# A change to a kernel

A Trainium2 kernel in raw Bass. Each change is traced through the code before it is run; then its result is given, and at the end why.

## The inputs

From the reference program:

~~~python
D_MODEL = 2048
BATCH = 1
SEQ = 512
DEPTH = 1
N_MIXERS = 3
HEAD_DIM = 64
N_HEADS = D_MODEL // HEAD_DIM
BRANCH = N_HEADS * HEAD_DIM
N_KV_A = N_HEADS // 8
KV_A = N_KV_A * HEAD_DIM
WINDOW = 128
BLOCK = 128
NORM_EPS = 1e-6
NEG = -1e30
A_COLS = BRANCH + 2 * KV_A + BRANCH
B_COLS = 4 * BRANCH
C_COLS = 4 * BRANCH + N_HEADS
DEPTH_2 = 2
MEM_TOKENS = 256
EPS = 1e-6
ROPE_THETA = 10000.0
Q_BLOCK = 128
MLA_HEADS = D_MODEL // 256
QK_NOPE_DIM = 128
QK_ROPE_DIM = 64
QK_HEAD_DIM = QK_NOPE_DIM + QK_ROPE_DIM
V_HEAD_DIM = 128
Q_LORA_RANK = D_MODEL // 4
KV_LORA_RANK = D_MODEL // 8
MLA_WIDTH = MLA_HEADS * V_HEAD_DIM
CONV_WIDTH = D_MODEL // 4
CONV_K = 3
MEM_HEADS = 4
MEM_HEAD_DIM = D_MODEL // 16
MEM_WIDTH = MEM_HEADS * MEM_HEAD_DIM
MIX_WIDTH = MLA_WIDTH + CONV_WIDTH + MEM_WIDTH
IN_SPLITS = (Q_LORA_RANK, KV_LORA_RANK, QK_ROPE_DIM, CONV_WIDTH, CONV_WIDTH, CONV_WIDTH, MEM_WIDTH, MIX_WIDTH)
_drawn_inputs = setup_inputs
def setup_inputs(seed=0):
    out = dict(first_inputs(seed))
    for name, value in second_inputs(seed + 1).items():
        if name != "x":
            out[name + "_2"] = value
    return out
def setup_inputs(seed=0):
    import zlib
    import numpy as np
    out = dict(_drawn_inputs(seed))
    spreads = {}
    factors = {'q_norm_g_2': 8.0, 'kv_norm_g_2': 8.0, 'mem_norm_g_2': 8.0, 'post_norm_g_2': 3.068}
    for name, (base, spread) in spreads.items():
        noise = np.random.default_rng([zlib.crc32(name.encode()), seed]).standard_normal(out[name].shape)
        drawn = base * np.exp(spread * noise) if base else spread * noise
        out[name] = __import__('jax').numpy.asarray(drawn.astype(out[name].dtype))
    for name, factor in factors.items():
        out[name] = (out[name] * factor).astype(out[name].dtype)
    return out
~~~

## The kernel

This version passes the check below. Parts that the changes do not touch are left out, as marked.

~~~python
def build(nc, xT, memT, mem, pos, gains, gain_row, sinks, consts, window, w1, w2, out):
    from contextlib import ExitStack
    import numpy as np
    import concourse.bass as bass
    from concourse import mybir
    F32, F32R, I32 = mybir.dt.float32, mybir.dt.float32r, mybir.dt.int32
    ACT = mybir.ActivationFunctionType
    ALU = mybir.AluOpType
    AX = mybir.AxisListType
    P = 128
    D, S, MEM = 2048, 512, 256
    KT, TB, MB = D // P, S // P, MEM // P
    EPS = 1e-6
    CW = KT * P
# ... lines 15 to 18 left out
    LAYERS, MLA, MH, CT = 2, 8, 4, 4
# ... lines 20 to 24 left out
    QRT, KVRT = 4, 2
    HALVED = len(KEYS) + MLA // 2
    QW = (2 * P, P)
    UK = [QRT * w for w in QW]
    UV = UK[0] + KVRT * P
    HW = (UV + KVRT * 2 * P, UK[1] + KVRT * P)
# ... lines 31 to 33 left out
    PRE, QG, KVG, TAP = 0, 16, 20, 22
    IDENT, ONES, SLOPE, FREQ, PHASE, SIGN, C_COLS = 0, 128, 256, 288, 289, 290, 291
# ... lines 36 to 52 left out
    A, B = PAIRS - 2, PAIRS - 1
    q_a, q_b, z_a, z_b = chunk1(PAIR1, A), chunk1(PAIR1 + 1, A), chunk1(PAIR1, B), chunk1(PAIR1 + 1, B)
    wo_first = chunk1(PAIR1 + 2, B)
    X_PARTS = (slice(0, 2), slice(2, 4), slice(4, 8), slice(8, 12), slice(12, 16))
    FIRST = (slice(0, 512), slice(512, 1024), slice(1024, 2048))
# ... lines 58 to 63 stand in the diff
    T1 = QUADS * 2 * SEEN * BLK
    ODD = KT // 2
    HT = 2
    CG = D // 512
    XR = 3
# ... lines 69 to 71 left out
    EARLY, AHEAD = 5, 7
    SPLIT_AT = (0, 1, 3, 4, 6, 7, 9, 10)
    def sq_no(l, which):
        return l * SQ_LAYER + (0, KT, 2 * KT, 2 * KT + QRT, SQ_LAYER)[which - 2]
    def loads_of(l, w):
# ... lines 77 to 82 stand in the diff
    ctx = ExitStack()
    with ctx:
        free = [(nc.sbuf_base + 63) // 64 * 64]
        def sb(name, cols, dt=F32, at=None):
            if at is None:
                at = free[0]
                free[0] += (cols * 4 + 63) // 64 * 64
            return nc.alloc_sbuf_tensor_at(name, [P, cols], dt, offset=at)
# ... lines 91 to 98 left out
        m1 = m0 + 4 * KT * MEM
# ... lines 100 to 102 left out
        cst, ones_r = sb("cst", C_COLS), sb("ones_r", P, F32R, at=c0 + 4 * ONES)
# ... lines 104 to 106 left out
        zt0 = free[0]
        zt, posi = sb("zt", S, at=zt0), sb("posi", S, I32, at=zt0)
        kr_hi = sb("kr_hi", S, F32R)
        r_mem = sb("r_mem", MEM)
        qr = sb("qr", S, F32R, at=free[0])
        sqacc, sq = sb("sqacc", S), sb("sq", 2 * S)
        turns = sb("turns", S, I32, at=free[0])
        dg = sb("dg", S)
# ... lines 115 to 121 stand in the diff
        win = sb("win", TB * 256, at=m1 + 12288)
        memrow1 = sb("memrow1", D, at=m1 + 2048)
        memrow0, sqx = sb("memrow0", D, at=a0 + 8192), sb("sqx", 4 * S, at=a0)
        kt = sb("kt", 2 * S, at=a0)
        x_rows, x_piece = sb("x_rows", TB * D, at=m0), [sb(f"x_piece{n}", 4 * S, at=a0 + 8192 * n) for n in range(2)]
        prob_m = sb("prob_m", TB * MEM, at=m0 + 12288)
        qn_lo, kn_lo = sb("qn_lo", S, F32R, at=m0 + 12288), sb("kn_lo", S, F32R, at=m0 + 14336)
        qn_hi, kn_hi = sb("qn_hi", S, F32R, at=m1), sb("kn_hi", S, F32R, at=m1 + 2048)
        pt2, pt2_low = sb("pt2", TB * S, at=m0 + 12288), sb("pt2_low", TB * S, F32R, at=m0 + 12288)
        l_lo = sb("l_lo", (QRT + KVRT) * S, F32R, at=m1 + 4096)
# ... lines 132 to 137 left out
        qacc, rxx = sb("qacc", S, at=a0 + 4096), sb("rxx", S, at=m1)
        qm_hi, qm_lo = sb("qm_hi", S, F32R, at=m1), sb("qm_lo", S, F32R, at=m1 + 2048)
# ... lines 140 to 151 left out
        ms, r, nt, half = st[:, 0:4], st[:, 4:8], st[:, 8:12], st[:, 12:16]
        mx, nm, ls, es, rl = (st[:, 16 + 8 * i:24 + 8 * i] for i in range(5))
        ss, r_rows = st[:, 56:58], st[:, 58:62]
        ssq, tot = st[:, 80:96], st[:, 96:100]
        r_sq, r_scale, r_minus = (st[:, 64 + 4 * i:68 + 4 * i] for i in range(3))
        acc = [ctx.enter_context(nc.psum_tensor(f"acc{s}", [P, 512], F32)) for s in range(2)]
        ov = [ctx.enter_context(nc.psum_tensor(f"ov{s}", [P, 512], F32)) for s in range(2)]
        sc = ctx.enter_context(nc.psum_tensor("sc", [P, 2048], F32))
        def bank(b, n=512, off=0):
            return sc[:, 512 * b + off:512 * b + off + n]
        def tile(t, n=S):
            return slice(t * n, (t + 1) * n) if isinstance(t, int) else bass.ds(t * n, n)
        last_sums = [[bank(b) for b in range(TB)], (acc[0][:, :], ov[1][:, :], acc[1][:, :], ov[0][:, :])]
        def last_at(cg, b):
            return last_sums[cg % 2][b]
        def keys_half(x, n):
            return x[:, :].rearrange("p (c x) -> p c x", c=2 * QUADS)[:, :, n * P:(n + 1) * P]
        def row_part(b, n):
            return slice(b * D + n * 512, b * D + (n + 1) * 512)
# ... lines 171 to 177 left out
        def sem(name):
            return ctx.enter_context(nc.semaphore(name))
        loaded = [sem("loaded0"), sem("loaded1")]
        consts_in, pos_in, gains_in, window_in = (sem(f"{n}_in") for n in ("consts", "pos", "gains", "window"))
        x_in = [sem(f"x_in{c}") for c in range(len(X_PARTS))]
        first_in = [[sem(f"first_in{s}{n}") for n in range(2)] for s in range(2)]
        hi_first, lo_first = ([sem(f"{n}0"), sem(f"{n}1")] for n in ("hi_first", "lo_first"))
        memrows_in, memory_in, residual_in = sem("memrows_in"), sem("memory_in"), [sem(f"residual_in{n}") for n in range(XR)]
        x_last_in = [sem(f"x_last_in{c}") for c in range(4)]
        x_stored, stored_first, stored, out_stored = (sem(f"{n}_stored") for n in ("x", "residual_first", "residual", "out"))
        waited = sem("waited")
        hi_done, lo_done, chunk_done, hi_half = sem("hi_done"), sem("lo_done"), sem("chunk_done"), sem("hi_half")
        evacuated = [sem("evacuated0"), sem("evacuated1")]
        squared, added, sums_done, ms_done, rs_done = (
            sem(n) for n in ("squared", "added", "sums_done", "ms_done", "rs_done"))
        x_squared, x_added = sem("x_squared"), sem("x_added")
        diag_done, r_done, norm_link, half_set = (sem(n) for n in ("diag_done", "r_done", "norm_link", "half_set"))
        h_hi_done, h_even, h_odd, h_done = (sem(n) for n in ("h_hi_done", "h_even", "h_odd", "h_done"))
        y_hi_done, y_done, h_half_read = sem("y_hi_done"), sem("y_done"), sem("h_half_read")
        mem_ss, r_mem_done = sem("mem_ss"), sem("r_mem_done")
        m_normed, m_hi_done, m_done, mk_in = (sem(n) for n in ("m_normed", "m_hi_done", "m_done", "mk_in"))
        scaled, x_new = sem("scaled"), sem("x_new")
        row_done, row_squared, row_scaled, row_link, row_ready = (
            sem(n) for n in ("row_done", "row_squared", "row_scaled", "row_link", "row_ready"))
# ... lines 202 to 207 stand in the diff
        turned1, pt1_out, pt1_in, values1, tanh1, y1 = (
            sem(n) for n in ("turned1", "pt1_out", "pt1_in", "values1", "tanh1", "y1"))
        lat_normed, lat_hi_done, lat_done = sem("lat_normed"), sem("lat_hi_done"), sem("lat_done")
        mkv_hi_done, mkv_lo_done, qm_hi_done, ptm_hi_done = (sem(n) for n in ("mkv_hi_done", "mkv_lo_done", "qm_hi_done", "ptm_hi_done"))
        kr_link, kr_hi_done, conv_link, u_pad = (sem(n) for n in ("kr_link", "kr_hi_done", "conv_link", "u_pad"))
        scores_m, soft_m_link, shift_m, exp_m, probs_m, turned_m, ptm_done, values_m, om_done = (
            sem(n) for n in ("scores_m", "soft_m_link", "shift_m", "exp_m", "probs_m", "turned_m", "ptm_done", "values_m", "om_done"))
        qk_hi_done, rot_link, qr_hi_done, qk_done, v_done = (sem(n) for n in ("qk_hi_done", "rot_link", "qr_hi_done", "qk_done", "v_done"))
        v_first_lo, v_second_hi, v_second_lo = sem("v_first_lo"), sem("v_second_hi"), sem("v_second_lo")
        scores2, soft2_link, shift2, exp2 = (sem(n) for n in ("scores2", "soft2_link", "shift2", "exp2"))
        turned2, pt2_out, pt2_in, pt2_hi, pt2_lo, values2, tanh2, gate_b, y_a, y_b = (
            sem(n) for n in ("turned2", "pt2_out", "pt2_in", "pt2_hi", "pt2_lo", "values2", "tanh2", "gate_b", "y_a", "y_b"))
# ... lines 220 to 222 left out
        def _(sp):
            sp.dma_start(gn[:, :], gains).then_inc(gains_in, 16)
            def load(c, src, width=CW):
                if c.back is not None:
                    sp.wait_ge(lo_done, c.n + (1 - c.back))
                sp.dma_start(raw[c.slot][:, 0:width], src).then_inc(loaded[c.slot], 16)
            def load_x(c):
                part = slice(X_PARTS[c].start * S, X_PARTS[c].stop * S)
                sp.dma_start(g[:, part], xT[:, part]).then_inc(x_in[c], 16)
# ... lines 232 to 247 left out
            sp.dma_start(snk[:, :], sinks.partition_broadcast(P)).then_inc(window_in, 16)
# ... lines 249 to 251 left out
            def move_first(i):
                for par in range(2):
                    sp.wait_ge(turned1, i * 2 + (par + 1))
                    to, src = (x.rearrange("p (a n x) -> p a n x", a=QUADS, n=2)[:, :, par, :] for x in (turned_dram, pt1[:, 0:T1]))
                    sp.dma_start(to, src).then_inc(pt1_out, 16)
                sp.wait_ge(pt1_out, i * 32 + 32)
                for keys in range(QUADS):
                    sp.dma_start(pt1[keys * BLK:(keys + 1) * BLK, 0:T1].rearrange("p (a x) -> p a x", a=QUADS),
                                 turned_dram.rearrange("(a p) (k x) -> k p a x", a=QUADS, k=QUADS)[keys]).then_inc(pt1_in, 16)
            def move_out(no):
                for n in range(2):
                    sp.wait_ge(turned2, (no - 1) * TB + (2 * n + 2))
                    to, src = (x.rearrange("p (a h x) -> p h a x", a=QUADS, h=2)[:, n] for x in (turned2_dram, pt2[:, :]))
                    sp.dma_start(to, src).then_inc(pt2_out, 16)
            def move_in(no):
                sp.wait_ge(pt2_out, no * 32)
                for keys in range(QUADS):
                    sp.dma_start(pt2[keys * BLK:(keys + 1) * BLK, :].rearrange("p (a x) -> p a x", a=QUADS),
                                 turned2_dram.rearrange("(a p) (k x) -> k p a x", a=QUADS, k=QUADS)[keys]).then_inc(pt2_in, 16)
# ... lines 271 to 325 left out
            for n in range(2 * TB):
                part = tile(n, D // 2)
                sp.wait_ge(row_ready, n + 1)
                sp.dma_start(out[:, part], g[:, part]).then_inc(out_stored, 16)
            sp.wait_ge(out_stored, 2 * TB * 16)
        @block.gpsimd
        def _(pool):
            def settle():
                pool.sem_inc(waited, 1)
            def add_square(to, no, slot):
                pool.wait_ge(squared, no + 1)
                pool.wait_ge(added, no + 2)
                pool.tensor_tensor(to[:, :], to[:, :], sq[:, tile(slot)], ALU.add).then_inc(added, 1)
            def add_first_squares(to, no):
                pool.wait_ge(squared, no + 2)
                pool.tensor_tensor(to[:, :], sq[:, 0:S], sq[:, S:2 * S], ALU.add).then_inc(added, 2)
            def add_squares(to, no, tiles):
                add_first_squares(to, no)
                with pool.Fori(1, tiles // 2) as i:
# ... lines 345 to 349 left out
            pool.sem_inc(added, 2)
# ... lines 351 to 362 left out
            with pool.Fori(0, KVH // 2) as n:
                for j in range(2):
                    with pool.Fori(0, PAIRS // KVH) as m:
# ... lines 366 to 382 left out
            for l in range(LAYERS):
                pool.wait_ge(y_hi_done, l * KT + KT)
                settle()
                if l == 0:
                    pool.dma_start(posi[:, :], pos.partition_broadcast(P)).then_inc(pos_in, 16)
                pool.dma_start(area[:, :], memT).then_inc(memory_in, 16)
                add_squares(sqacc, sq_no(l, POSTN), KT)
                root(norm_no(l, POSTN))
                root(norm_no(l, PREN))
# ... lines 392 to 398 stand in the diff
            pool.wait_ge(stored_first, LAYERS * 16 * len(STORE_FIRST))
            pool.wait_ge(stored, LAYERS * 16 * len(STORE_LAST))
            for c in range(4):
                if c >= 2:
                    pool.wait_ge(x_turned, (c - 1) * 16)
                pool.dma_start(x_piece[c % 2][:, :], residual[:, LAYERS, tile(c, 4 * S)]).then_inc(x_last_in[c], 16)
            for b in range(TB):
                pool.wait_ge(ms_done, norm_no(LAYERS, POSTN) + b + 1)
                pool.tensor_tensor(r[:, b:b + 1], ms[:, b:b + 1], half[:, b:b + 1], ALU.pow).then_inc(rs_done, 1)
        @block.tensor
        def _(pe):
# ... lines 410 to 443 left out
            def features_first():
                c, d, lag = chunk1(0), chunk1(1), 4
                def wait_piece(ch, k):
                    for n, part in enumerate(FIRST[:2]):
                        if k * P == part.start:
# ... lines 449 to 492 left out
            def rows_low_last(c, tiles, to, x_hi, x_lo, n, meanwhile):
                pe.wait_ge(hi_done, c.n + 1)
                cols = CW // tiles
                for low_ in range(2):
                    if low_:
                        pe.wait_ge(lo_done, c.n + 1)
                    for b in range(n // P):
                        for pause, other in meanwhile:
                            if (low_, b) == pause:
                                other()
                        for j in range(tiles):
                            w, x = tile(j, cols), slice(j * n + b * P, j * n + (b + 1) * P)
                            if low_:
# ... lines 506 to 510 left out
            def sums(count_on, squares, of=sqacc, one=ones_r[:, 0:1].bitcast(F32)):
                pe.wait_ge(count_on, squares)
                for b in range(TB):
                    ins = pe.matmul(ov[0][:, b:b + 1], of[:, tile(b, P)], one, start=True, stop=True)
                ins.then_inc(sums_done, 1)
            def spread(no, to, n=S, diag=dg):
                pe.wait_ge(diag_done, no + 1)
# ... lines 518 to 527 stand in the diff
            features_first()
            rows_low_last(chunk1(2), KT // 2, lambda b: bank(b, 256), h_hi, h_lo, S,
                          (((1, 1), first_sums),))
            rows(chunk1(3), KT // 2, KT // 2, lambda b: bank(b, 256), h_hi, h_lo, S, ((1, lambda: spread(0, ov[0][:, :])),))
            def scores_first(i):
                pe.wait_ge(q_split, i + 1)
                pe.wait_ge(kcur_done, i * 3 + 3)
                for b in range(TB):
                    for par in range(2):
                        to = bank(2 * par + b // 2, 256, b % 2 * 256)
# ... lines 538 to 541 left out
            def values_first(i):
                pe.wait_ge(pt1_in, i * (QUADS * 16) + QUADS * 16)
                pe.wait_ge(vcur_done, i * 2 + 2)
                pe.wait_ge(y1, i + 1)
                for kb in range(TB):
                    at, n = 2 * kb * BLK, (2 if kb < TB - 1 else 1) * BLK
                    for par, rows_ in enumerate(HALVES):
                        to = ov[par][rows_, kb * P:kb * P + QUADS * n].rearrange("p (b a i) -> p a b i", a=QUADS, i=BLK)
                        src = pt1[:, 0:T1].rearrange("p (a n x) -> p a n x", a=QUADS, n=2)[:, :, par, at:at + n]
                        src = src.rearrange("p a (b i) -> p a b i", i=BLK)
                        ins = pe.matmul(to, vcur[:, kb * P + par * HD:kb * P + (par + 1) * HD], src,
                                        start=kb == 0, stop=kb == TB - 1, skip_group_check=True)
                ins.then_inc(values1, 1)
            def pair(i, first):
                features(chunk1(PAIR1, i), h_hi, h_lo,
                         meanwhile=[(9, lambda: spread(1, ov[1][:, 0:MEM], MEM, zt))] if first else [])
# ... lines 558 to 561 left out
            with pe.Fori(1, A) as i:
# ... lines 563 to 595 left out
            def out_product(l):
                with pe.Fori(1, KT // 2) as i:
# ... lines 598 to 600 left out
            for l in range(LAYERS):
# ... lines 602 to 611 left out
                def memory_values(c):
# ... lines 613 to 615 left out
                    for b in range(MB):
                        for j in range(MVT[c]):
                            k = sum(MVT[:c]) + j
                            w, x = tile(j), slice(k * MEM + b * P, k * MEM + (b + 1) * P)
                            ins = passes(bank(2 + b), hi[ch.slot][:, w], lo[ch.slot][:, w], m_hi[:, x], m_lo[:, x],
# ... lines 621 to 624 left out
                sums(added, sq_no(l, PREN) + 2)
                memory_keys(0, ov[1][:, 0:MEM], 12, lambda: spread_parts(norm_no(l, POSTN), bank(0)))
                memory_values(2)
                memory_keys(1, ov[1][:, MEM:2 * MEM])
                memory_values(3)
                memory_keys(2, bank(1, MEM))
                memory_values(4)
                memory_keys(3, bank(1, MEM, MEM))
# ... lines 633 to 635 left out
                features(chunk2(l, QL + 3), h_hi, h_lo, meanwhile=[(12, lambda: sums(added, sq_no(l, QN) + 2))])
                def spread_prenorm():
                    pe.wait_ge(mk_in, l * 2 + 2)
                    spread_parts(norm_no(l, PREN), bank(1))
                features(chunk2(l, KVL), h_hi, h_lo, meanwhile=[(8, spread_prenorm)])
                sums(added, sq_no(l, KVN) + 2, qacc)
# ... lines 642 to 652 stand in the diff
                    pe.wait_ge(mkv_lo_done, l * 2 + 1)
                    for b in range(TB):
                        q, k = tile(b, P), tile(c, MEM)
                        ins = passes(bank(b, MEM), qm_hi[:, q], qm_lo[:, q], mk_hi[:, k], mk_lo[:, k], True, True)
                    ins.then_inc(scores_m, 1)
                def turn_mem(c):
                    pe.wait_ge(probs_m, l * MH + (c + 1))
                    for b in range(TB):
                        for k in range(MB):
                            ins = pe.transpose(bank(b, P, k * P), prob_m[:, b * MEM + k * P:b * MEM + (k + 1) * P], ident)
                    ins.then_inc(turned_m, 1)
                def values_mem(c):
# ... lines 665 to 667 left out
                    for k in range(MB):
                        w = slice(k * 512 + c * P, k * 512 + (c + 1) * P)
                        ins = passes(ov[0][:, :], mv_hi[:, w], mv_lo[:, w], ptm_hi[:, tile(k)], ptm_lo[:, tile(k)],
# ... lines 671 to 681 left out
                def project(c, j):
                    begin(c)
                    for k in range(QRT):
                        product(c, acc[c.slot][:, :], k * QW[j], tile(KVRT + k), k == 0, k == QRT - 1)
                    for k in range(KVRT):
                        ins = product(c, ov[1][:, :], UK[j] + k * P, tile(k), k == 0, k == KVRT - 1)
                    return ins
                def project_pair(c):
                    for k in range(QRT):
                        product(c, bank(0), k * QW[0] + P, tile(KVRT + k), k == 0, k == QRT - 1)
                    for b in range(TB):
                        for k in range(KVRT):
                            ins = product(c, bank(1 + b // 2, 2 * P, b % 2 * 2 * P), UV + k * 2 * P,
                                          slice(k * S + b * P, k * S + (b + 1) * P), k == 0, k == KVRT - 1, True)
                    return ins
                def scores_head(no, i, j):
                    pe.wait_ge(v_done, l * (MLA // 2) + (i + 1))
                    pe.wait_ge(qk_done, no)
                    for b in range(TB):
                        q = tile(b, P)
                        passes(bank(b), qn_hi[:, q], qn_lo[:, q], kn_hi[:, :], kn_lo[:, :], True, False)
                        pe.matmul(bank(b), qr[:, q], kr_hi[:, :], start=False, stop=False)
                        pe.matmul(bank(b), qr[:, q], kr_lo[:, :], start=False, stop=True).then_inc(scores2, 1)
                def values_head(no, i, j):
                    pe.wait_ge((v_first_lo, v_second_lo)[j], l * (MLA // 2) + (i + 1))
                    pe.wait_ge(y_a, no)
                    to = ov[0][:, :].rearrange("p (h b a i) -> p a h b i", h=2, b=2, a=QUADS)
                    for k in range(TB):
                        if k % 2 == 0:
                            pe.wait_ge(pt2_lo, (no - 1) * 2 + (k // 2 + 1))
                        high_, low_ = (x[:, :].rearrange("p (a h k b i) -> p k a h b i", a=QUADS, h=2, k=TB, b=2)[:, k] for x in (pt_hi, pt2_low))
# ... lines 713 to 793 left out
        def _(act):
# ... lines 795 to 799 left out
            def split_halves(c):
                act.wait_ge(loaded[c.slot], (c.uses + 1) * 16)
                act.wait_ge(chunk_done, c.n + (1 - c.back))
                for n in range(2):
                    part = tile(n, CW // 2)
                    act.activation(hi[c.slot][:, part], raw[c.slot][:, part], ACT.Copy).then_inc((hi_half, hi_done)[n], 1)
            def multiplied(c):
                act.wait_ge(chunk_done, c.n + 1)
            def square(src, no, slot):
                act.wait_ge(added, no + 1)
                act.activation(sq[:, tile(slot)], src, ACT.Square).then_inc(squared, 1)
# ... lines 811 to 823 left out
            def x_hi(part):
                act.wait_ge(x_in[X_PARTS.index(part)], 16)
# ... lines 826 to 884 left out
            act.wait_ge(r_done, 2)
            act.activation(ones_r[:, :], ones, ACT.Copy)
            act.activation(r_mem[:, :], ov[1][:, 0:MEM], ACT.Copy).then_inc(r_mem_done, 1)
# ... lines 888 to 941 left out
            for l in range(LAYERS):
# ... lines 943 to 948 left out
                for t in range(KT):
# ... lines 950 to 966 left out
                    if t == FIRST_SQUARES[1] + 2:
                        for n in range(2):
                            square(g[:, tile(FIRST_SQUARES[n])], sq_no(l, PREN) + n, n)
# ... lines 970 to 975 left out
                def latent_square(t, which, j):
                    c = chunk2(l, QL + j) if which == QN else chunk2(l, KVL + j)
                    act.wait_ge(evacuated[c.slot], c.accs + 1)
                    square(g[:, tile(t)], sq_no(l, which) + j, j % 2)
                def memory_keys(half_, src):
                    act.activation(mk[:, tile(half_)], src, ACT.Copy).then_inc(mk_in, 1)
                split(chunk2(l, QL + 2))
                act.wait_ge(stored_first, (l + 1) * 16 * len(STORE_FIRST))
                latent(QL + 1, MLA + KVRT + 1)
                split(chunk2(l, QL + 3))
                for n in range(2, KT):
                    square(g[:, tile(SQUARES[n])], sq_no(l, PREN) + n, n % 2)
                memory_keys(0, ov[1][:, :])
                memory_keys(1, bank(1))
                act.activation(mv[:, :], sc[:, 1024:2048], ACT.Copy)
                latent(QL + 2, MLA + KVRT + 2)
                split(chunk2(l, KVL))
                for j in range(3):
                    latent_square(MLA + KVRT + j, QN, j)
                latent(QL + 3, MLA + KVRT + 3)
# ... lines 996 to 1002 stand in the diff
                split(chunk2(l, KPE))
                latent(KVL + 1, MLA + 1)
                latent_square(MLA + 1, KVN, 1)
                def latent_hi(t, slot, count):
                    act.wait_ge(lat_normed, count)
                    act.activation(m_hi[:, tile(t)], htmp[:, tile(slot)], ACT.Copy).then_inc(lat_hi_done, 1)
                split(chunk2(l, CONV))
                for j in range(QRT):
                    latent_hi(KVRT + j, j % 2, l * 6 + (j + 1))
# ... lines 1012 to 1015 left out
                with act.Fori(0, CT // 2) as i:
# ... lines 1017 to 1019 left out
                for j in range(KVRT):
                    latent_hi(j, j, l * 6 + (QRT + j + 1))
                act.wait_ge(lat_done, l * 6 + 6)
                def turned_mem(c):
                    act.wait_ge(turned_m, l * MH + (c + 1))
                    for b in range(TB):
                        act.activation(ptm_hi[:, :].rearrange("p (k q) -> p k q", k=MB)[:, :, tile(b, P)],
                                       bank(b, MEM).rearrange("p (k q) -> p k q", k=MB), ACT.Copy).then_inc(ptm_hi_done, 1)
                for raw_, hi_ in ((mk, mk_hi), (mv, mv_hi)):
                    act.activation(hi_[:, :], raw_[:, :], ACT.Copy).then_inc(mkv_hi_done, 1)
                for c in range(MH):
# ... lines 1031 to 1039 left out
                    for b in range(TB):
                        ins = act.activation(prob_m[:, tile(b, MEM)], bank(b, MEM), ACT.Exp, scale=r_scale[:, b:b + 1],
                                             bias=nm[:, b:b + 1], accum_out=ls[:, b:b + 1])
                    ins.then_inc(exp_m, 1)
                def pt_high(no):
                    act.wait_ge(pt2_in, no * (QUADS * 16))
                    for n in range(2):
                        act.activation(keys_half(pt_hi, n), keys_half(pt2, n), ACT.Copy).then_inc(pt2_hi, 1)
                def head(i, j, first=False, last=False):
# ... lines 1049 to 1094 left out
                    act.activation(tz, dg[:, :], ACT.Tanh, scale=0.5).then_inc(tanh2, 1)
# ... lines 1096 to 1125 left out
        def _(dve):
# ... lines 1127 to 1130 left out
            def split_halves(c, count):
                for n in range(2):
                    part = tile(n, CW // 2)
                    if n == 0:
                        dve.wait_ge(hi_half, count)
                    else:
                        dve.wait_ge(hi_done, c.n + 1)
                    ins = dve.tensor_tensor(lo[c.slot][:, part], raw[c.slot][:, part], hi[c.slot][:, part].bitcast(F32), ALU.subtract)
                ins.then_inc(lo_done, 1)
            class Links:
                def __init__(self, sem_, start):
                    self.sem, self.start, self.n = sem_, start, 0
                def then(self, ins):
                    self.n += 1
                    ins.then_inc(self.sem, 1)
                    dve.wait_ge(self.sem, self.start + self.n)
            def newton(no, link, n=TB):
                dve.wait_ge(rs_done, no + 1)
                link.then(dve.tensor_tensor(nt[:, 0:n], r[:, 0:n], r[:, 0:n], ALU.mult))
                link.then(dve.tensor_tensor(nt[:, 0:n], nt[:, 0:n], ms[:, 0:n], ALU.mult))
                link.then(dve.tensor_scalar(nt[:, 0:n], nt[:, 0:n], -0.5, 1.5, ALU.mult, ALU.add))
                link.then(dve.tensor_tensor(r[:, 0:n], r[:, 0:n], nt[:, 0:n], ALU.mult))
            def diagonal(n=TB, diag=dg):
# ... lines 1154 to 1163 stand in the diff
            def norm(no, link, features_, sums_, n=TB, diag=dg):
                dve.tensor_scalar(ms[:, 0:n], sums_, 1.0 / features_, EPS, ALU.mult, ALU.add).then_inc(ms_done, 1)
                newton(no, link, n)
                if no < 2:
                    diagonal(n, diag)
                else:
                    diagonals(link)
# ... lines 1171 to 1185 stand in the diff
                dve.sem_inc(m, 1)
            dve.wait_ge(gains_in, 16)
            def split_first(s, n):
                if n < 2:
# ... lines 1190 to 1192 left out
                part = FIRST[n]
                dve.tensor_tensor(lo[s][:, part], raw[s][:, part], hi[s][:, part].bitcast(F32),
                                  ALU.subtract).then_inc(lo_first[s] if n < 2 else lo_done, 1)
            def x_lo(part):
                for t in range(part.start, part.stop):
# ... lines 1198 to 1200 left out
            def add_x_squares(pairs):
                for w in pairs:
# ... lines 1203 to 1206 left out
                    dve.tensor_tensor(sq[:, :], a, sqx[:, tile(w % 2, 2 * S)], ALU.add).then_inc(x_added, 2 if w == 1 else 1)
# ... lines 1208 to 1222 left out
            dve.tensor_tensor(sqacc[:, :], sq[:, 0:S], sq[:, S:2 * S], ALU.add).then_inc(x_added, 1)
            split(chunk1(3))
            dve.wait_ge(consts_in, 16)
            token_norm(0, Links(norm_link, 0), 1, D)
            dve.tensor_copy(r_rows, r)
            split(chunk1(PAIR1))
            dve.wait_ge(r_done, 1)
            dve.tensor_copy(r_x[:, :], ov[0][:, :]).then_inc(r_x_in, 1)
# ... lines 1231 to 1237 left out
            norm(1, Links(norm_link, 4), D, ss, MB, zt)
# ... lines 1239 to 1244 left out
            def softmax_front(i):
                dve.wait_ge(scores1, i + 2)
                for par in range(2):
                    link = Links(soft1_link, i * 12 + par * 3)
                    half_, part = tile(par, 1024), tile(par, TB)
# ... lines 1250 to 1255 left out
                    dve.tensor_scalar(nm[:, part], mx[:, part], -1.0, None, ALU.mult).then_inc(shift1, 1)
            def softmax_back(i, meanwhile=None):
                for par in range(2):
                    link = Links(soft1_link, i * 12 + (6 + par * 3))
                    part = tile(par, TB)
# ... lines 1261 to 1294 left out
            def gate_first(i, zc, meanwhile=None):
# ... lines 1296 to 1300 left out
                dve.scalar_tensor_tensor(sg, tz, 1.0, zt[:, :], ALU.add, ALU.mult).then_inc(sg_done, 1)
# ... lines 1302 to 1311 left out
            def y_lo_tile(t, count):
                dve.wait_ge(y_hi_done, count)
# ... lines 1314 to 1372 left out
            rope = Links(rope_link, 0)
            def angles():
                ang, kf, tmp = cs[:, :], zt[:, :], dg[:, :]
# ... lines 1376 to 1380 left out
                for part in (TURN_A, TURN_B, TURN_C):
                    rope.then(dve.scalar_tensor_tensor(ang, kf, -part, ang, ALU.mult, ALU.add))
                rope.then(dve.tensor_scalar(ang, ang, cst[:, PHASE:PHASE + 1], None, ALU.add))
                for op, past, turn in ((ALU.is_gt, PI, -TWO_PI), (ALU.is_lt, -PI, TWO_PI)):
                    rope.then(dve.tensor_scalar(tmp, ang, past, turn, op, ALU.mult))
                    rope.then(dve.tensor_tensor(ang, ang, tmp, ALU.add))
                below_pi = float(np.nextafter(np.float32(np.pi), np.float32(0)))
                dve.tensor_scalar(ang, ang, below_pi, -below_pi, ALU.min, ALU.max).then_inc(angle_done, 1)
            def output(l):
# ... lines 1390 to 1401 left out
                with dve.Fori(2, KT // 2 - 1) as i:
# ... lines 1403 to 1411 left out
            def x_scaled(t, l):
                normed(g[:, tile(t)], g[:, tile(t)], gn[:, col(l * KT + (t + POST))], bank(0)).then_inc(scaled, 1)
            for l in range(LAYERS):
                output(l)
# ... lines 1416 to 1424 stand in the diff
                    dve.wait_ge(residual_in[slot], loads * 16)
                    dve.tensor_tensor(g[:, tile(t)], g[:, tile(t)], xr[:, tile(2 * slot + t % 2)], ALU.add).then_inc(x_new, 1)
                def h_low(t):
                    dve.wait_ge(h_hi_done, l * KT + (KT + t + 1))
# ... lines 1429 to 1446 left out
                def add_square(n):
                    dve.wait_ge(squared, sq_no(l, PREN) + (n + 1))
                    dve.wait_ge(added, sq_no(l, PREN) + (n + 2))
                    dve.tensor_tensor(sqacc[:, :], sqacc[:, :], sq[:, tile(n % 2)], ALU.add).then_inc(added, 1)
                dve.wait_ge(squared, sq_no(l, PREN) + 2)
                dve.tensor_tensor(sqacc[:, :], sq[:, 0:S], sq[:, S:2 * S], ALU.add).then_inc(added, 2)
# ... lines 1453 to 1455 left out
                dve.tensor_copy(g[:, tile(MLA + KVRT)], acc[first.slot][:, :]).then_inc(evacuated[first.slot], 1)
                split(chunk2(l, QL + 2))
                split(chunk2(l, QL + 3))
                for n in range(2, KT):
# ... lines 1460 to 1466 stand in the diff
                link.then(dve.tensor_tensor(r_sq, r, r, ALU.mult))
                split(chunk2(l, KVL + 1))
                def latents(first, tiles, gain, r_b, before):
                    for n in range(tiles):
                        if before + n >= 2:
                            dve.wait_ge(lat_done, l * 6 + (before + n - 1))
                        normed(htmp[:, tile(n % 2)], g[:, tile(MLA + first + n)], gn[:, col(l * GN + (GL + gain + n))], r_b)\
                            .then_inc(lat_normed, 1)
                        dve.wait_ge(lat_hi_done, l * 6 + (before + n + 1))
# ... lines 1476 to 1485 stand in the diff
                latents(KVRT, QRT, QG, bank(0), 0)
                kc = chunk2(l, KPE)
                link = Links(kr_link, l * 4)
                dve.wait_ge(r_x_in, l + 2)
                dve.wait_ge(chunk_done, kc.n + 1)
                src = acc[kc.slot]
                link.then(dve.tensor_tensor(rot[0:64, :], src[0:64, :], cs[0:64, :], ALU.mult))
                link.then(dve.tensor_tensor(dg[0:64, :], src[64:128, :], cs[64:128, :], ALU.mult))
                link.then(dve.tensor_tensor(rot[0:64, :], rot[0:64, :], dg[0:64, :], ALU.add))
                link.then(dve.tensor_tensor(rot[0:64, :], rot[0:64, :], r_h[0:64, :], ALU.mult))
                dve.wait_ge(kr_hi_done, l + 1)
                for half_ in HALVES:
# ... lines 1498 to 1510 stand in the diff
                        taps = [gn[:, col(l * GN + (i * 6 + (GL + TAP + 3 * j + n)))] for n in range(3)]
                        dve.wait_ge(chunk_done, gc.n + 1)
                        dve.tensor_tensor(cg, acc[gc.slot][:, :], rxx[:, :], ALU.mult).then_inc(evacuated[gc.slot], 1)
                        split(gb)
# ... lines 1515 to 1519 left out
                        for n in (1, 2):
                            link.then(dve.scalar_tensor_tensor(cv, u[:, n:n + S], taps[n], cv, ALU.mult, ALU.add))
                        link.then(dve.tensor_tensor(cv, cv, r_h, ALU.mult))
                        split(chunk2(l, CONV + 3 * j + 3, i, 6))
                        dve.wait_ge(chunk_done, gb.n + 1)
# ... lines 1525 to 1535 stand in the diff
                    dve.tensor_tensor(lo_[:, :], raw_[:, :], hi_[:, :].bitcast(F32), ALU.subtract).then_inc(mkv_lo_done, 1)
                def ptm_low(c):
                    for b in range(TB):
                        dve.wait_ge(ptm_hi_done, (l * MH + c) * TB + (b + 1))
                        to, hi_, src = (x.rearrange("p (k q) -> p k q", k=MB) for x in (ptm_lo[:, :], ptm_hi[:, :].bitcast(F32), bank(b, MEM)))
                        ins = dve.tensor_tensor(to[:, :, tile(b, P)], src, hi_[:, :, tile(b, P)], ALU.subtract)
                    ins.then_inc(ptm_done, 1)
                for c in range(MH):
                    no, ch = l * MH + (c + 1), chunk2(l, QM + c)
                    link = Links(soft_m_link, l * (2 * MH) + 2 * c)
                    def mem_out(c):
                        dve.wait_ge(values_m, l * MH + (c + 1))
                        dve.tensor_copy(g[:, tile(CT + c)], ov[0][:, :]).then_inc(om_done, 1)
# ... lines 1549 to 1557 left out
                    link.then(dve.tensor_reduce(mx[:, 0:TB], banks[:, :, 0:MEM], AX.X, ALU.max))
# ... lines 1559 to 1571 left out
                def y_head(no, t):
                    dve.wait_ge(values2, no + 1)
                    dve.scalar_tensor_tensor(g[:, tile(t)], ov[0][:, :], 0.5, sg, ALU.mult, ALU.mult).then_inc(y_a, 1)
                def rotate_pair(src, link):
                    for half_ in HALVES:
                        dve.tensor_tensor(rot[half_, :], src[half_, :], cs[0:64, :], ALU.mult)
                    for at in range(0, P, 32):
                        from_, sin_ = (at ^ 32), 64 + at % 64
                        ins = dve.tensor_tensor(dg[at:at + 32, :], src[from_:from_ + 32, :], cs[sin_:sin_ + 32, :], ALU.mult)
                    link.then(ins)
                    link.then(dve.tensor_tensor(rot[:, :], rot[:, :], dg[:, :], ALU.add))
                def head(i, j, first=False, last=False):
# ... lines 1584 to 1586 left out
                    link = Links(soft2_link, (no - 1) * (3 * TB))
# ... lines 1588 to 1631 left out
                    def turn(b):
                        dve.transpose(pt2[:, :].rearrange("p (a h k b i) -> p h b k a i", a=QUADS, h=2, k=TB, b=2)[:, b // 2, b % 2],
                                      prob2[:, tile(b)].rearrange("p (k a j) -> p k a j", k=TB, a=QUADS)).then_inc(turned2, 1)
# ... lines 1635 to 1655 left out
                    dve.tensor_tensor(dg[:, :], acc[gb.slot][:, :], r_h, ALU.mult).then_inc(evacuated[gb.slot], 1)
# ... lines 1657 to 1663 left out
                    dve.scalar_tensor_tensor(dg[:, :], tz, 1.0, dg[:, :], ALU.add, ALU.mult).then_inc(gate_b, 1)
                    dve.wait_ge(gate_b, no)
                    x = tile(h)
                    dve.scalar_tensor_tensor(g[:, x], g[:, x], 0.5, dg[:, :], ALU.mult, ALU.mult).then_inc(y_b, 1)
# ... lines 1668 to 1682 left out
            def scale_rows(cg, b):
                dve.wait_ge(row_squared, cg * TB + b + 1)
                part = row_part(b, cg)
                dve.tensor_tensor(g[:, part], last_at(cg, b), post_row[cg][:, :], ALU.mult).then_inc(row_scaled, 1)
# ... lines 1687 to 1699 left out
            for b in range(TB):
# ... lines 1701 to 1703 left out
                dve.tensor_scalar(ms[:, one], tot[:, one], 1.0 / D, EPS, ALU.mult, ALU.add).then_inc(ms_done, 1)
# ... lines 1705 to 1710 left out
                for n in range(2):
                    part = tile(2 * b + n, D // 2)
                    dve.scalar_tensor_tensor(g[:, part], g[:, part], r[:, one], x_rows[:, part], ALU.mult, ALU.add)\
                        .then_inc(row_ready, 1)
def kernel(**inputs):
# ... lines 1716 to 1719 left out
    P, D, S, MEM, KT = 128, 2048, 512, 256, 16
    a = {k: np.asarray(x) for k, x in inputs.items()}
    def turned(x):
# ... lines 1723 to 1745 left out
        mv, at = a["w_mv_2"][l].reshape(KT, P, 512).transpose(1, 0, 2), 0
# ... lines 1747 to 1780 left out
        np.eye(P, dtype=np.float32), np.ones((P, P), np.float32), np.broadcast_to(slopes, (P, 32)),
# ... lines 1782 to 1803 left out
~~~

## The check

Each version is built for the chip and then run in the instruction-level simulator with its race detector on. The run must end, and the outputs must be finite and agree with the reference within bounds. A version can fail by a data race, a semaphore race, a deadlock, NaN or inf, wrong values, a read of memory that it has not written, or a refusal by the build. The simulator fills memory that was never written with NaN and refuses most reads of bytes that still belong to an earlier tile.

## Change 1, to the kernel above

~~~diff
--- before.py
+++ after.py
@@ -58,6 +58,8 @@
     POSTN, PREN, QN, KVN = 2, 3, 4, 5
     def norm_no(l, which):
         return l * 4 + which
+    def spread_no(no):
+        return no + 1 - max(no - POSTN, 0) // 4
     SQ_LAYER = KT + KT + QRT + KVRT
     QUADS, BLK = P // 32, 32
     SEEN = 2 * TB - 1
@@ -77,6 +79,8 @@
         slot = w % XR
         return slot, l * len(range(slot, ODD, XR)) + (w // XR + 1)
     turned_dram = nc.dram_tensor("turned", (P, T1), F32, kind="Internal").ap()
+    squares_dram = nc.dram_tensor("squares", (P, S), F32, kind="Internal").ap()
+    factors_dram = nc.dram_tensor("factors", (S,), F32, kind="Internal").ap()
     turned2_dram = nc.dram_tensor("turned2", (P, TB * S), F32, kind="Internal").ap()
     residual = nc.dram_tensor("residual", (LAYERS + 1, P, KT * S), F32, kind="Internal").ap()\
         .rearrange("l p c -> p l c")
@@ -115,7 +119,7 @@
         r_x, qt, r_h = sqacc, dg, g[:, (KT - 1) * S:KT * S]
         s0 = free[0]
         st, r_hi = sb("st", 104), sb("r_hi", TB, F32R)
-        dg_hi, dg_kv_lo, dg_lo = sb("dg_hi", S, F32R, at=s0 - 4 * S), sb("dg_kv_lo", S, F32R, at=m1 + 2048), sb("dg_lo", S, F32R, at=zt0)
+        dg_hi, r_kv, dg_lo = sb("dg_hi", S, F32R, at=s0 - 4 * S), sb("r_kv", S, at=m1 + 2048), sb("dg_lo", S, F32R, at=zt0)
         post_row = (cs, zt, dg, sqacc)
         prob1, pt1 = sb("prob1", 2048, at=m0), sb("pt1", 2048, at=m0 + 8192)
         k_hi_all, vall = sb("k_hi_all", KVH * S, F32R, at=m1), sb("vall", TB * 256, at=m1 + 8192)
@@ -202,6 +206,8 @@
         x_turned, post_row_in = sem("x_turned"), sem("post_row_in")
         rope_link, angle_done, sin_done, r_x_in = sem("rope_link"), sem("angle_done"), sem("sin_done"), sem("r_x_in")
         k_hi_in, k_lo_in, q_hi_done, q_split, sg_done = (sem(n) for n in ("k_hi_in", "k_lo_in", "q_hi_done", "q_split", "sg_done"))
+        kv_turned, kv_out, kv_in, kv_factor, kv_factor_out, kv_factor_in = (
+            sem(f"kv_{n}") for n in ("turned", "out", "in", "factor", "factor_out", "factor_in"))
         kcur_pad, kcur_done, vcur_done, v_in = sem("kcur_pad"), sem("kcur_done"), sem("vcur_done"), sem("v_in")
         scores1, soft1_link, shift1, exp1 = (
             sem(n) for n in ("scores1", "soft1_link", "shift1", "exp1"))
@@ -392,7 +398,18 @@
                 add_squares(qacc, sq_no(l, QN), QRT)
                 root(norm_no(l, QN))
                 add_first_squares(qacc, sq_no(l, KVN))
+                pool.wait_ge(kv_turned, l + 1)
+                pool.dma_start(squares_dram, dg[:, :]).then_inc(kv_out, 16)
+                pool.wait_ge(kv_out, l * 16 + 16)
+                for c in range(QUADS):
+                    src = squares_dram.rearrange("(q i) (b c j) -> c i b q j", q=QUADS, c=QUADS, j=BLK)[c]
+                    to = dg[BLK * c:BLK * c + BLK, :].rearrange("p (b q j) -> p b q j", b=TB, q=QUADS)
+                    pool.dma_start(to, src).then_inc(kv_in, 16)
                 root(norm_no(l, KVN))
+                pool.wait_ge(kv_factor, l + 1)
+                pool.dma_start(factors_dram.rearrange("(b p) -> p b", p=P), r).then_inc(kv_factor_out, 16)
+                pool.wait_ge(kv_factor_out, l * 16 + 16)
+                pool.dma_start(r_kv[:, :], factors_dram.partition_broadcast(P)).then_inc(kv_factor_in, 16)
             pool.wait_ge(y_hi_done, LAYERS * KT + KT)
             for n in range(CG):
                 pool.dma_start(post_row[n][:, :], gain_row[tile(n, 512)].partition_broadcast(P)).then_inc(post_row_in, 16)
@@ -518,10 +535,10 @@
                 pe.matmul(to, ones, diag[:, 0:n], start=True, stop=True).then_inc(r_done, 1)
             for s in pe_from_one:
                 pe.sem_inc(s, 1)
-            def spread_parts(no, to, low_=dg_lo):
-                pe.wait_ge(diag_done, no + 1)
+            def spread_parts(no, to):
+                pe.wait_ge(diag_done, spread_no(no))
                 pe.matmul(to, ones_r[:, :], dg_hi[:, :], start=True, stop=False)
-                pe.matmul(to, ones_r[:, :], low_[:, :], start=False, stop=True).then_inc(r_done, 1)
+                pe.matmul(to, ones_r[:, :], dg_lo[:, :], start=False, stop=True).then_inc(r_done, 1)
             def first_sums():
                 pe.wait_ge(consts_in, 16)
                 sums(x_added, ODD + 1, one=ones[:, 0:1])
@@ -642,11 +659,9 @@
                 features(chunk2(l, KVL + 1), h_hi, h_lo)
                 spread_parts(norm_no(l, QN), bank(0))
                 features(chunk2(l, KPE), h_hi, h_lo)
-                sums(added, sq_no(l, KVN) + (KVRT + 2), qacc)
                 with pe.Fori(0, CT // 2) as i:
                     for j in range(6):
                         features(chunk2(l, CONV + j, i, 6), h_hi, h_lo)
-                spread_parts(norm_no(l, KVN), bank(1), dg_kv_lo)
                 def scores_mem(c):
                     ch = chunk2(l, QM + c)
                     pe.wait_ge(evacuated[ch.slot], ch.accs + 1)
@@ -996,7 +1011,7 @@
                 split(chunk2(l, KVL + 1))
                 latent_square(MLA + KVRT + 3, QN, 3)
                 act.wait_ge(stored, (l + 1) * 16 * len(STORE_LAST))
-                act.wait_ge(r_done, norm_no(l, PREN) + 1)
+                act.wait_ge(r_done, spread_no(norm_no(l, PREN)))
                 act.activation(r_h, bank(1), ACT.Copy).then_inc(r_x_in, 1)
                 latent(KVL, MLA)
                 latent_square(MLA, KVN, 0)
@@ -1154,10 +1169,10 @@
                 for b in range(n):
                     ins = dve.tensor_scalar(diag[:, tile(b, P)], ident, r[:, b:b + 1], None, ALU.mult)
                 ins.then_inc(diag_done, 1)
-            def diagonals(link, low_=dg_lo):
+            def diagonals(link):
                 link.then(dve.tensor_copy(r_hi[:, :], r))
                 link.then(dve.tensor_tensor(nt, r, r_hi[:, :].bitcast(F32), ALU.subtract))
-                for diag, part in ((dg_hi, r_hi[:, :].bitcast(F32)), (low_, nt)):
+                for diag, part in ((dg_hi, r_hi[:, :].bitcast(F32)), (dg_lo, nt)):
                     for b in range(TB):
                         ins = dve.tensor_scalar(diag[:, tile(b, P)], ident, part[:, b:b + 1], None, ALU.mult)
                 ins.then_inc(diag_done, 1)
@@ -1171,15 +1186,13 @@
             def token_norm(no, link, count, features_):
                 dve.wait_ge(sums_done, count)
                 norm(no, link, features_, ov[0][:, 0:TB])
-            def latent_norm(no, link, count, features_):
-                dve.wait_ge(sums_done, count)
-                link.then(dve.tensor_tensor(nt, ov[0][:, 0:TB], r_sq, ALU.mult))
+            def latent_factor(no, link, sums_, features_):
+                link.then(dve.tensor_tensor(nt, sums_, r_sq, ALU.mult))
                 dve.tensor_scalar(ms, nt, 1.0 / features_, EPS, ALU.mult, ALU.add).then_inc(ms_done, 1)
                 newton(no, link)
-                link.then(dve.tensor_tensor(r, r, r_rows, ALU.mult))
-                diagonals(link, dg_lo if no % 4 == QN % 4 else dg_kv_lo)
+                return dve.tensor_tensor(r, r, r_rows, ALU.mult)
             def norm_links(l, which):
-                return Links(norm_link, l * 29 + (8, 14, 21, 29)[which - 2])
+                return Links(norm_link, l * 27 + (8, 14, 21, 29)[which - 2])
             def normed(to, src, gain, r_b):
                 return dve.scalar_tensor_tensor(to, src, gain, r_b, ALU.mult, ALU.mult)
             for m in dve_from_one:
@@ -1416,9 +1429,9 @@
                 split_halves(chunk2(l, MEMORY + 1), l * HALVED + 1)
                 for c in (chunk2(l, QL), chunk2(l, QL + 1)):
                     dve.wait_ge(evacuated[c.slot], c.accs)
-                token_norm(norm_no(l, POSTN), norm_links(l, POSTN), l * 4 + 2, D)
+                token_norm(norm_no(l, POSTN), norm_links(l, POSTN), l * 3 + 2, D)
                 split(chunk2(l, MEMORY + 2), MW[2])
-                dve.wait_ge(r_done, norm_no(l, POSTN) + 1)
+                dve.wait_ge(r_done, spread_no(norm_no(l, POSTN)))
                 def x_sum(t):
                     slot, loads = loads_of(l, t // 2)
                     dve.wait_ge(scaled, l * KT + (t + 1))
@@ -1460,7 +1473,7 @@
                     add_square(n)
                 split(chunk2(l, KVL))
                 link = norm_links(l, PREN)
-                token_norm(norm_no(l, PREN), link, l * 4 + 3, D)
+                token_norm(norm_no(l, PREN), link, l * 3 + 3, D)
                 dve.tensor_copy(r_rows, r)
                 dve.tensor_scalar(r_scale, r, MEM_SCALE, None, ALU.mult)
                 dve.tensor_scalar(r_minus, r, -MEM_SCALE, None, ALU.mult)
@@ -1476,10 +1489,13 @@
                         x = tile(first + n)
                         dve.tensor_tensor(l_lo[:, x], htmp[:, tile(n % 2)], m_hi[:, x].bitcast(F32),
                                           ALU.subtract).then_inc(lat_done, 1)
-                latent_norm(norm_no(l, QN), norm_links(l, QN), l * 4 + 4, QRT * P)
+                link = norm_links(l, QN)
+                dve.wait_ge(sums_done, l * 3 + 4)
+                link.then(latent_factor(norm_no(l, QN), link, ov[0][:, 0:TB], QRT * P))
+                diagonals(link)
                 split(chunk2(l, KPE))
                 split(chunk2(l, CONV))
-                dve.wait_ge(r_done, norm_no(l, QN) + 1)
+                dve.wait_ge(r_done, spread_no(norm_no(l, QN)))
                 for j in range(QRT):
                     c = chunk2(l, QL + j)
                     dve.wait_ge(evacuated[c.slot], c.accs + 1)
@@ -1498,13 +1514,20 @@
                     ins = dve.tensor_tensor(kr_lo[half_, :], rot[0:64, :], kr_hi[0:64, :].bitcast(F32), ALU.subtract)
                 ins.then_inc(evacuated[kc.slot], 1)
                 split(chunk2(l, CONV + 1))
-                latent_norm(norm_no(l, KVN), norm_links(l, KVN), l * 4 + 5, KVRT * P)
+                dve.wait_ge(added, sq_no(l, KVN) + (KVRT + 2))
+                dve.transpose(dg[:, :], qacc[:, :]).then_inc(kv_turned, 1)
+                dve.wait_ge(kv_turned, l + 1)
                 dve.tensor_tensor(rxx[:, :], r_h, r_h, ALU.mult)
                 dve.memset(u[:, 0:1], 0.0)
                 dve.memset(u[:, S + 1:S + 2], 0.0).then_inc(u_pad, 1)
                 dve.wait_ge(u_pad, l + 1)
                 dve.sem_inc(waited, 1)
-                with dve.Fori(0, CT // 2) as i:
+                for i in range(CT // 2):
+                    if i == 1:
+                        link = norm_links(l, KVN)
+                        dve.wait_ge(kv_in, l * (QUADS * 16) + QUADS * 16)
+                        link.then(dve.tensor_reduce(tot, dg[:, :].rearrange("p (b n) -> p b n", b=TB), AX.X, ALU.add))
+                        latent_factor(norm_no(l, KVN), link, tot, KVRT * P).then_inc(kv_factor, 1)
                     for j in range(2):
                         gc, xi, gb = (chunk2(l, CONV + 3 * j + n, i, 6) for n in range(3))
                         link = Links(conv_link, l * (4 * CT) + (i * 8 + 4 * j))
@@ -1525,11 +1548,11 @@
                         dve.tensor_tensor(g[:, tile(i * 2 + j)], acc[gb.slot][:, :], cv, ALU.mult)\
                             .then_inc(evacuated[gb.slot], 1)
                         split(chunk2(l, CONV + 3 * j + 4, i, 6))
-                dve.wait_ge(r_done, norm_no(l, KVN) + 1)
+                dve.wait_ge(kv_factor_in, l * 16 + 16)
                 for j in range(KVRT):
                     c = chunk2(l, KVL + j)
                     dve.wait_ge(evacuated[c.slot], c.accs + 1)
-                latents(0, KVRT, KVG, bank(1), QRT)
+                latents(0, KVRT, KVG, r_kv[:, :], QRT)
                 banks = sc[:, :].rearrange("p (b n) -> p b n", b=TB)
                 for n, (raw_, hi_, lo_) in enumerate(((mk, mk_hi, mk_lo), (mv, mv_hi, mv_lo))):
                     dve.wait_ge(mkv_hi_done, l * 2 + (n + 1))
~~~

### Trace

1. The hunks in order.
 - `spread_no(no)` is new: a count for `diag_done` and `r_done`.
 - `squares_dram` (128, 512) and `factors_dram` (512,) are new DRAM tensors.
 - `dg_kv_lo` at `m1 + 2048` becomes `r_kv`, F32, same place and size.
 - Six semaphores `kv_*` are added.
 - Pool: for KVN it moves `dg` to DRAM and back in four DMAs, then `r` to DRAM and back as a broadcast into `r_kv`.
 - PE: `spread_parts` loses `low_`. The KVN `sums` (into `ov[0]`) and the KVN spread (into `bank(1)`) are removed.
 - ACT: the PREN wait on `r_done` uses `spread_no`.
 - DVE: `diagonals`, `latent_factor`, `norm_links` (29 to 27) and the `sums_done` counts (4 to 3 a layer) change. `qacc` is transposed into `dg`, the conv `Fori` becomes a Python loop with the KVN factor at `i == 1`, and `latents` takes `r_kv`.

2. Do the `diag_done`/`r_done` counts agree? Norms 0 and 1 give two increments. Each layer now gives three: POSTN, PREN, QN. For l=0, `spread_no` of 2, 3, 4 is 3, 4, 5. For l=1, the numbers are 6, 7, 8: 7-1=6, 8-5//4=7, 9-6//4=8. All six are exact.

3. `sums_done`: `first_sums` gives 1. Each layer's printed sums are the POSTN one (`sq_no(l, PREN) + 2`), the PREN one (`QN + 2`) and the QN one (`KVN + 2`, of `qacc`). The waits are l*3+2, +3, +4: 2, 3, 4, then 5, 6, 7. They agree.

4. `norm_link`: norms 0 and 1 use 4 each, so 8. POSTN uses newton 4 plus diagonals 2, reaching 14. PREN uses 6 plus `r_sq`, reaching 21. QN uses nt 1, newton 4, the outer `link.then` on the returned product 1, and diagonals 2, reaching 29. KVN uses reduce 1, nt 1, newton 4, reaching 35; its product increments `kv_factor` instead. 8 + 27 = 35 matches layer 1's start. In the QN call the inner links are emitted while the argument is evaluated, so the outer one comes last, as counted. The link base of the final row norms is in left-out lines and stays open.

5. `ms_done` and `rs_done`: `latent_factor` still increments `ms_done` once for KVN, and `root(norm_no(l, KVN))` still runs once. Numbers for newton are unchanged.

6. Is `qacc` complete when transposed? The start value of `added` is 2, and `add_first_squares` adds 2 for KVN, so the target is sq_no+4. The DVE waits for `sq_no(l, KVN) + (KVRT + 2)`, the same number. Pool overwrites `qacc` with KVN squares only after `root` of QN, which needs the DVE's `ms_done` after `sums_done`, so PE has finished reading the QN sum.

7. Is `dg` free for the transpose? `dg_hi` sits at `s0 - 4 * S`, and the allocation directly before `s0` is `dg` of 2048 bytes, so they coincide. PE read it for QN; the DVE passed `dve.wait_ge(r_done, spread_no(norm_no(l, QN)))`. The kr rotation's use of `dg[0:64]` ended in a linked add whose completion was waited for. The transpose write is safe.

8. The data layout. The VectorE transpose works in 32x32 blocks, as the Trainium skill's VectorE page says. So dg[32q+i, 128b+32c+j] holds feature 32q+j of token 128b+32c+i. The source view for c gives (i, b, q, j) = squares[32q+i, 128b+32c+j]. The destination is partition 32c+i, column 128b+32q+j. For c=0 these are partitions 0 to 31; for c=3, 96 to 127. Partition p, block b then holds 128 features of token 128b+p. The reduction over `"p (b n) -> p b n"` gives `tot[p, b]`, the column order that `r_sq` and `r_rows` use. As an example, token 300 = 2*128+44 is c=1, i=12, so partition 44, column 2. Correct.

9. DMA ordering. Pool waits `kv_turned` ≥ l+1 before reading `dg`. The wait `kv_out` ≥ l*16+16 stands before any DMA writes `dg` or reads `squares_dram`. The DMA page of the Trainium skill says only the full increment means all data landed. The DVE waits `kv_in` ≥ 64, then 128: four DMAs of 16 a layer, with no later one in flight. Closed.

10. Does any instruction write `dg` in conv trip i=0 while the DMAs use it? Some conv lines are left out. The old version kept `dg_hi`, the same bytes, alive from before the loop until the PE spread after it, and those conv lines are unchanged, so they cannot have written it. The same argument covers `m1 + 2048`, formerly `dg_kv_lo`. `rxx` ends at m1+2048 and `l_lo` starts at m1+4096, so `r_kv` touches neither.

11. `r_kv` lives on into `latents`. Its next tenant is `qm_lo`. The old order allowed that write only once memory attention began. ACT's mkv and later work waits `lat_done` ≥ l*6+6, which follows the last DVE read of `r_kv`. The printed readers and waiters leave no gap.

12. Factor transfer. `r` is multiplied by `r_rows` with `kv_factor` attached to that instruction; Pool waits for it. The write view `"(b p) -> p b"` puts r[p, b] at 128b+p, and the broadcast read makes column s the factor of token s. `kv_factor_out` is waited before the read, and the DVE waits `kv_factor_in` ≥ 16, then 32. Pool's next write of `r` comes after `kv_factor_out`. Reuse of either DRAM tensor in layer 1 lies behind DVE waits of layer 0.

13. Are the DMA patterns legal? The SBUF side keeps the partition in dim 0 with later dims inside the row. The DRAM source has four dims: [512,32], [128,4], [16384,4], [1,32]. The factor write has 4-byte elements, which the skill describes as one descriptor per element, slow but not refused: 512 of them. A builder limit on dims is not stated by the Trainium skill, so a small refusal risk remains. The transpose takes 4-byte data in SBUF, and the reduction reads an SBUF view. Both are legal.

14. Deadlock? The DVE increments `kv_turned` before conv and first waits on Pool at i=1. Pool needs only `squared`, `kv_turned`, its own DMAs, `ms_done` and `kv_factor`, each produced by the DVE or ACT before the matching DVE wait. PE needs nothing new: its conv chunks depend on evacuations and splits, and trip i=0's come before the DVE's wait. ACT's latent squares of KVN do not need the DVE's conv. No cycle.

15. The unrolled loop: `i` is 0 and 1, and `tile` accepts an int. `conv_link` bases are l*16 + 0, 4, 8, 12. `link` is reassigned in the j loop after the KVN block, so no link count leaks. `chunk2` with an int index is left out; the printed chunk calls use ints for the other arguments.

16. Removed PE work: do `ov[0]` and `bank(1)` lose an order? `scores_mem` waits `mkv_lo_done`, behind all latents, and ACT's read of `bank(1)` reached the DVE by `r_x_in` ≥ l+2. `values_mem` writes `ov[0]` behind its waits on `ptm_done` and `mkv_lo_done`, which the DVE raises after its QN read. Both are ordered.

17. Forecast: counts, layouts and lifetimes agree. The riskiest new access is the DMA return into `dg`, closed by `pool.wait_ge(kv_out, l * 16 + 16)` and the DVE's `kv_in` wait. What remains is a builder limit on the four-dim source and a link base in unseen lines. A pass is expected.

Verdict before the run: it passes the check (chance of passing: 77 in 100).

### Result

The version was refused by the build.

~~~text
ValueError: Your last dimension for factors ap.ap=[[1, 128], [128, 4]] isn't contiguous! This results in O(n) DMAs for 1 element each. Fix or silence with `dma_start(..., allow_slow_non_contiguous=True)` or `with nc.allow_non_contiguous_dma(reason=...)`, which add [1, 1] padding
  line 1823, in kernel: build(nc, *aps, out)
  line 337, in build: @block.gpsimd
  line 410, in _: pool.dma_start(factors_dram.rearrange("(b p) -> p b", p=P), r).then_inc(kv_factor_out, 16)
~~~

## Trying a fix

Steps 12 and 13 named the factor write `"(b p) -> p b"` and its one-element descriptors but took them for merely slow; the message refuses `[[1, 128], [128, 4]]`, whose last step is 128 elements. A repair must keep four contiguous elements per partition in DRAM and let VectorE, not a DMA, restore token order from `r_kv`.

~~~diff
--- before.py
+++ after.py
@@ -408,5 +408,5 @@
                 root(norm_no(l, KVN))
                 pool.wait_ge(kv_factor, l + 1)
-                pool.dma_start(factors_dram.rearrange("(b p) -> p b", p=P), r).then_inc(kv_factor_out, 16)
+                pool.dma_start(factors_dram.rearrange("(p b) -> p b", p=P), r).then_inc(kv_factor_out, 16)
                 pool.wait_ge(kv_factor_out, l * 16 + 16)
                 pool.dma_start(r_kv[:, :], factors_dram.partition_broadcast(P)).then_inc(kv_factor_in, 16)
@@ -1484,5 +1484,6 @@
                         if before + n >= 2:
                             dve.wait_ge(lat_done, l * 6 + (before + n - 1))
-                        normed(htmp[:, tile(n % 2)], g[:, tile(MLA + first + n)], gn[:, col(l * GN + (GL + gain + n))], r_b)\
+                        to, src = (x.rearrange("p (b q) -> p b q", b=TB) for x in (htmp[:, tile(n % 2)], g[:, tile(MLA + first + n)]))
+                        normed(to, src, gn[:, col(l * GN + (GL + gain + n))], r_b)\
                             .then_inc(lat_normed, 1)
                         dve.wait_ge(lat_hi_done, l * 6 + (before + n + 1))
@@ -1500,5 +1501,5 @@
                     c = chunk2(l, QL + j)
                     dve.wait_ge(evacuated[c.slot], c.accs + 1)
-                latents(KVRT, QRT, QG, bank(0), 0)
+                latents(KVRT, QRT, QG, bank(0).rearrange("p (b q) -> p b q", b=TB), 0)
                 kc = chunk2(l, KPE)
                 link = Links(kr_link, l * 4)
@@ -1553,5 +1554,5 @@
                     c = chunk2(l, KVL + j)
                     dve.wait_ge(evacuated[c.slot], c.accs + 1)
-                latents(0, KVRT, KVG, r_kv[:, :], QRT)
+                latents(0, KVRT, KVG, r_kv[:, :].rearrange("p (q b) -> p b q", b=TB), QRT)
                 banks = sc[:, :].rearrange("p (b n) -> p b n", b=TB)
                 for n, (raw_, hi_, lo_) in enumerate(((mk, mk_hi, mk_lo), (mv, mv_hi, mv_lo))):
~~~

The write view becomes `[[4, 128], [1, 4]]`, and the broadcast stays contiguous. Column 4q+b of `r_kv` holds token 128b+q, which the view `p b q` meets exactly; all three tensors in `normed` now have the same shape. No count or space changes. The risks are a builder limit on `scalar_tensor_tensor` with two free dims, and faults in the vector block, such as integer `i` in `chunk2`, which the refusal in the Pool block probably hid. Chance of passing: 80 in 100.

The patched version passed the check.

The run confirms that the write as `"(p b) -> p b"` is accepted and that the permuted read of `r_kv` keeps the values right; it was not run on a chip. The patch cures the fault for the check and keeps the whole change. In exchange, VectorE reads `r_kv` with a step of 4 elements. "A repair must" is too strong: the message itself also offers an opt-in, `allow_slow_non_contiguous=True`, for the view as it was. The new view of `bank(0)` was not tested alone.

## Why change 1 failed

The rule comes from the message: in a raw Bass kernel like this one, the builder refuses a DMA whose last dimension is not contiguous unless the call, or a `with nc.allow_non_contiguous_dma(...)` around it, opts in. The DMA page of the Trainium skill gives the cost of such a pattern, one descriptor per element, and advises rearranging it. Before the change no DMA carried the KVN factors: VectorE put them on diagonals and TensorE spread them into `bank(1)`, so the rule had nothing to refuse there.

On a chip. The build refuses this version, so no program exists and nothing reaches a chip.

The trace in hindsight. Step 13 went wrong. It computed the right facts, "4-byte elements, which the skill describes as one descriptor per element", and then closed with "slow but not refused", which the message refutes. It placed the remaining refusal risk on the four-dim source of the squares transfer, yet the patched version passed with that source unchanged. With the message's rule in hand, writing out each view's last step finds the fault: the squares views end in `j` with step 1 on both sides, and the broadcast read ends in a step of 1, which leaves the factor write.

Step 10 rests on the old kernel: that `dg` and `m1 + 2048` were untouched in the loop is inferred from the old lifetimes, which the patched version supports but does not prove. Step 17 ranked the return into `dg` as the riskiest access and passed over the factor write.

To carry over. When a change adds a DMA through a rearranged DRAM view, write its step and count pairs: in raw Bass, a last dimension of several elements whose step is above 1 is refused by this builder unless the kernel opts in. Where the DRAM tensor is only a stopover, store it in the order that is contiguous for the DMA and let a compute engine's view restore the wanted order.
